# A change to a kernel

A Trainium2 kernel in raw Bass. Each change is traced through the code before it is run; then its result is given, and at the end why.

## The inputs

From the reference program:

~~~python
D_MODEL = 2048
BATCH = 1
SEQ = 256
DEPTH = 2
GRID_W = 64
CTX_LEN = 256
HEAD_DIM = 128
Q_BLOCK = 128
ROPE_BASE = 10000.0
EPS = 1e-6
NEG_INF = -1e30
A_HEADS = 8
A_QK_DIM = 64
A_V_DIM = 128
B_HEADS = 8
B_KV_HEADS = 2
WINDOW = 128
NBAND = (WINDOW + Q_BLOCK - 1) // Q_BLOCK
PAD = NBAND * Q_BLOCK
BAND = (2 * NBAND + 1) * Q_BLOCK
C_HEADS = 8
C_KV_HEADS = 2
D_HEADS = 8
D_Q_RANK = 512
D_KV_RANK = 256
D_NOPE = 128
D_ROPE = 64
D_V = 128
A_Q = A_HEADS * 2 * A_QK_DIM
A_K = A_HEADS * 2 * A_QK_DIM
A_V = A_HEADS * A_V_DIM
A_IN = A_Q + A_K + A_V
B_Q = B_HEADS * HEAD_DIM
B_K = B_KV_HEADS * HEAD_DIM
B_V = B_KV_HEADS * HEAD_DIM
B_IN = B_Q + B_K + B_V
C_Q = C_HEADS * HEAD_DIM
C_K = C_KV_HEADS * HEAD_DIM
C_V = C_KV_HEADS * HEAD_DIM
C_IN = C_Q + C_K + C_V
D_IN = D_Q_RANK + D_KV_RANK + D_ROPE
MIX_WIDTH = A_HEADS * A_V_DIM + B_HEADS * HEAD_DIM
EVEN_IN = A_IN + B_IN + MIX_WIDTH
ODD_IN = C_IN + D_IN + MIX_WIDTH
N_EVEN = (DEPTH + 1) // 2
N_ODD = DEPTH // 2
def setup_inputs(seed=0):
    out = dict(first_inputs(seed))
    for name, value in second_inputs(seed + 1).items():
        if name != "x":
            out[name + "_2"] = value
    return out
def setup_inputs(seed=0):
    import zlib
    import numpy as np
    out = dict(_drawn_inputs(seed))
    spreads = {}
    factors = {'b_mod': 8.0,
     'norm_g': 8.0,
     'final_g': 2.796,
     'a_lam_q1': 8.0,
     'a_lam_k1': 3.128,
     'a_lam_q2': 200.0,
     'a_lam_k2': 3.507,
     'a_sub_g': 8.0,
     'b_sink': 8.0,
     'c_q_g': 8.0,
     'c_k_g': 8.0,
     'd_q_a_g': 8.0,
     'd_kv_a_g': 8.0,
     'd_w_q_b': 4.572,
     'norm_g_2': 3.874,
     'b_mod_2': 3.98,
     'na_rpb_2': 200.0,
     'pool_scale_2': 15.185,
     'rw_w2_2': 8.0,
     'rw_a0_2': 2.677,
     'rw_k_k_2': 158.101,
     'rw_k_a_2': 4.757,
     'rw_lnx_g_2': 64.0,
     'rw_lnx_b_2': 200.0}
    for name, (base, spread) in spreads.items():
        noise = np.random.default_rng([zlib.crc32(name.encode()), seed]).standard_normal(out[name].shape)
        drawn = base * np.exp(spread * noise) if base else spread * noise
        out[name] = jnp.asarray(drawn.astype(out[name].dtype))
    for name, factor in factors.items():
        out[name] = (out[name] * factor).astype(out[name].dtype)
    return out
~~~

## The kernel

This version passes the check below. Parts that the changes do not touch are left out, as marked.

~~~python
import numpy as np
import concourse.bass as bass
from concourse import mybir
from concourse.alu_op_type import AluOpType as ALU
from contextlib import ExitStack
P = 128
D = 2048
KT = D // P
NL = 256
NC = 256
T = NC + NL
COLS = 256
EPS = 1e-6
LNX_EPS = 64e-5
GRID = 64
# ... lines 16 to 18 left out
def rope_tables(dim):
# ... lines 20 to 23 left out
    col = (pos % GRID).astype(np.float32)
    ang = np.concatenate([inv[:, None] * row[None], inv[:, None] * col[None]], 0).astype(np.float32)
# ... lines 26 to 54 left out
        before = (i[:, None] < i[None, :CH]) if d == 0 else (i[:, None] > i[None, :CH])
# ... lines 56 to 69 left out
def resets():
    m = np.ones((P, T), np.float32)
    m[:, ::CH] = 0.0
    return m
def panels(w, cols=None):
    w = np.asarray(w)
    if cols is not None:
        w = w[:, cols]
# ... lines 78 to 86 left out
def lay_out(i):
# ... lines 88 to 91 left out
    a["ng"] = tiled(np.stack([i["norm_g"][0], i["norm_g"][1], i["norm_g_2"][0], i["final_g"], i["final_g_2"]]))
# ... lines 93 to 126 left out
    a["c_mat"] = np.stack([np.eye(P, dtype=np.float32), np.ones((P, P), np.float32), block_ones(64)], 1)
# ... lines 128 to 138 left out
        self.sem, self.n = sem, 0
# ... lines 140 to 147 left out
class Fast:
    def __init__(self, f, kind, j, landed, low, top, sums, b, t, banks, cols, dst, work, same, sums_used, n_sum):
# ... lines 150 to 152 left out
        self.banks, self.cols, self.dst, self.work = banks, cols, dst, work
# ... lines 154 to 159 left out
class Norm:
    def __init__(self, tiles, n, cols, out, g, sq, r, banks):
        self.tiles, self.n, self.cols, self.out, self.g = tiles, n, cols, out, g
        self.sq, self.r, self.banks = sq, r, banks
def spread(counts, n):
    total, ends, done, at = sum(counts), [0] * n, 0, 0
# ... lines 166 to 172 left out
def build(nc, A, out):
# ... lines 174 to 177 left out
    with ctx:
        def sb(name, shape):
            return ctx.enter_context(nc.sbuf_tensor(name, shape, f32))
        def sem(name):
            return ctx.enter_context(nc.semaphore(name))
        spill = nc.dram_tensor("x_aside", (P, KT, NL), f32, kind="Internal").ap()
        xl = sb("x_latent", [P, KT, NL])
        xc = sb("x_context", [P, KT, NC])
# ... lines 186 to 189 left out
        ident, ones, head_ones = (mats[:, n, :] for n in range(3))
# ... lines 191 to 193 left out
        gain2 = sb("gain2", [P, KT])
# ... lines 195 to 199 left out
        ng = sb("ng", [P, KT, 5])
# ... lines 201 to 209 left out
        ps = ctx.enter_context(nc.psum_tensor("ps", [P, 8, 512], f32))
# ... lines 211 to 217 left out
        WK = 13440
# ... lines 219 to 224 left out
        lsq = z(WK, 2, 512)
        lacc = z(WK + 1024, 512)
        lr = z(WK + 1536, 512)
        lr2 = z(WK + 2048, 512)
# ... lines 229 to 235 left out
        xlf = xl[:, :, :].rearrange("p a t -> p (a t)")
# ... lines 237 to 245 left out
        s_pass = sem("s_pass")
        s_evac = [sem("s_evac0"), sem("s_evac1")]
        s_mrows = sem("s_mrows")
        s_mrow = sem("s_mrow")
        s_mcol = sem("s_mcol")
        s_mod = sem("s_mod")
        s_lsq = sem("s_lsq")
        s_lsu = sem("s_lsu")
        s_lacc = sem("s_lacc")
        s_lsum = sem("s_lsum")
# ... lines 256 to 261 stand in the diff
        s_dve = sem("s_dve")
        s_cexp = sem("s_cexp")
        s_cond = sem("s_cond")
        s_sq = sem("s_sq")
        s_sqused = sem("s_sqused")
        s_ms = sem("s_ms")
        s_rms = sem("s_rms")
        s_normed = sem("s_normed")
        s_rot = sem("s_rot")
        s_roped = sem("s_roped")
        s_sc = sem("s_sc")
# ... lines 273 to 455 left out
        for at, (name, j) in enumerate(ring):
# ... lines 457 to 524 left out
        for hd in range(8):
            for q in range(4):
                nk = NC if q < 2 else T
# ... lines 528 to 532 left out
        for hd in range(8):
            for q in range(4):
                nk = NC if q < 2 else T
# ... lines 536 to 541 left out
        for hd in range(8):
            for q in range(2):
                cols = slice(q * P, (q + 1) * P)
                g = hd // 4
                unit("c", nk=T, scale=P ** -0.5, out=y256[:, hd, cols], sets=[[(q_c[:, hd, cols], k_c[:, g, :])]],
                     v=[v_c[:, t, g * P:(g + 1) * P] for t in range(4)])
                unit("d", nk=T, scale=192 ** -0.5, out=y256[:, 8 + hd, cols],
                     sets=[[(qn[:, hd, cols], kn[:, hd, :]), (qp[:, hd // 2, cols], kpeh[:, hd % 2, :])]],
                     v=[v_d[:, t, hd * P:(hd + 1) * P] for t in range(4)])
        for pair in range(8):
            for q, hd in ((0, 2 * pair), (0, 2 * pair + 1), (1, 2 * pair), (1, 2 * pair + 1)):
                cols, r = slice(q * P, (q + 1) * P), 64 * (hd % 2)
                unit("n", nk=T, scale=64 ** -0.5, out=y256[r:r + 64, hd // 2, cols], dv=64, vrow=r,
                     pair_out=y256[:, hd // 2, cols],
                     bias=rpb[:, 2 - 2 * q:6 - 2 * q, hd, :], mask="bias",
                     sets=[[(q_n[r:r + 64, hd // 2, cols], k_n[r:r + 64, hd // 2, :])]],
# ... lines 558 to 576 left out
        def head_units(tiles, gs, sq, r, banks):
            return [Norm(tiles=[t], n=P, cols=T, out=[t], g=[g], sq=sq, r=r, banks=banks) for t, g in zip(tiles, gs)]
# ... lines 579 to 584 left out
        norm("d1", [Norm(tiles=[cq[:, t, :] for t in range(4)], n=512, cols=NL, out=[cq[:, t, :] for t in range(4)],
                         g=[dg[:, t:t + 1] for t in range(4)], sq=z(6656, 4, 512), r=z(8704, 2, 512), banks=(5,))])
        norm("d2", [Norm(tiles=[ckv[:, t, :] for t in range(2)], n=256, cols=T, out=[ckv[:, t, :] for t in range(2)],
# ... lines 588 to 598 left out
        def pair_view(t, n):
            return t[:, n, :].rearrange("p (a t) -> p a t", t=T)[:, :, NC:T]
        rope_units("a", [pair_view(qk_a, n) for n in range(8)], 64)
        rope_units("b", [pair_view(q_b, n) for n in range(4)] + [pair_view(k_b, 0)], 128)
        rope_units("c", [q_c[:, 2 * n:2 * n + 2, :] for n in range(4)] + [k_c[:, :, NC:T]], 128)
        rope_units("dk", [kpe[:, :, NC:T]], 64)
# ... lines 605 to 649 left out
        def half_rows(hf):
            return slice(64 * hf, 64 * hf + 64)
# ... lines 652 to 660 left out
        late_t = [h[:, 2 * n:2 * n + 2, 0:NC] for n in range(3)]
# ... lines 662 to 667 left out
        lsq3, lacc3, lr3 = z(15296, 2, NL), z(15808, NL), z(16064, NL)
        def quarters(x, hk):
            return x[:, 0:hk, 0:P], x[:, 0:hk, P:NL], x[:, hk:2 * hk, 0:P], x[:, hk:2 * hk, P:NL]
        h_parts = quarters(h[:, :, NC:T], 8)
        h_sums = h[:, 0:8, 0:P], h[:, 0:8, P:NC], h[:, 8:16, P:NC], h[:, 8:16, 0:P]
        y_parts = [quarters(y256[:, 8 * b:8 * b + 8, :], 4) for b in range(3)]
        y_sums = []
        for b, at in enumerate((0, 10240, 15296)):
# ... lines 676 to 692 left out
        def add_fast(kind, j, landed, low, top, sums, b, t, banks, cols, dst, work, same, sums_used, pool=False):
            n_sum[0] += 0 if pool else 1
            fasts.append(Fast(len(fasts), kind, j, landed, low, top, sums, b, t, banks, cols, dst, work, same, sums_used,
# ... lines 696 to 771 left out
        def _(sp):
# ... lines 773 to 798 left out
            sp.dma_start(xl[:, :, :], A["x"]).then_inc(s_x0l, 16)
# ... lines 800 to 813 left out
            for n in fetch_order:
                slot, after, src, cols = loads[n]
# ... lines 816 to 822 left out
                for half in range(2):
                    sp.dma_start(fast_slots[slot][:, half * cols:half * cols + cols], src[:, half * cols:half * cols + cols])\
                        .then_inc(s_gw[slot], 16)
            for n in range(4):
                sp.wait_ge(s_out, 4 * (n + 1))
                sp.dma_start(out[:, 4 * n:4 * n + 4, :], xl[:, 4 * n:4 * n + 4, :]).then_inc(s_end, 16)
            sp.wait_ge(s_end, 16 * 4)
        @block.gpsimd
        def _(pool):
            loads = [(cond, A["cond"], s_first), (sel, A["c_sel"], s_small), (bmod, A["bmod"], s_small), (ng, A["ng"], s_small),
                     (mats[:, 0:3, :], A["c_mat"], s_small), (rope, A["c_rope"], s_const),
                     (hg, A["hg"], s_const), (dg, A["dg"], s_const), (rwp, A["rwp"], s_const)]
            for dst, src, landed in loads:
                pool.dma_start(dst[tuple(slice(None) for _ in dst.shape)], src).then_inc(landed, 16)
            pool.dma_start(sink[:, :], A["sink"].broadcast_to([P, 8])).then_inc(s_const, 16)
            pool.dma_start(lamv[:, :, :], A["lam"].rearrange("(o a) b -> o a b", o=1).broadcast_to([P, 4, 64]))\
# ... lines 839 to 844 left out
            pool.dma_start(xl[:, :, :], A["x"]).then_inc(s_x, 16)
# ... lines 846 to 851 left out
            pool.dma_start(spill, xl[:, :, :]).then_inc(s_spill, 16)
# ... lines 853 to 866 left out
            for it in range(8):
# ... lines 868 to 872 left out
                for n in range(20):
                    if n >= 8:
                        pool.wait_ge(s_pp, 20 * it + n - 7)
                    tt(am[:, n % 8, :, :, :], dsb[:, :, n % 4, :, :],
                       lvm[:, n // 4:n // 4 + 1, :].rearrange("p (a b) t -> p a b t", a=1).broadcast_to([P, 2, 2, CH]),
# ... lines 878 to 885 left out
                for d in range(2):
                    tt(fas[:, d, :].rearrange("p (c t) -> p c t", t=CH), far[:, d, 0, :].rearrange("p (c t) -> p c t", t=CH),
                       dprev[:, d, :].rearrange("p (c o) -> p c o", o=1).broadcast_to([P, 8, CH]), ALU.mult)
                for d in range(2):
                    last = tt(frs[:, d, :].rearrange("p (c t) -> p c t", t=CH),
                              far[:, d, 1, NC:T].rearrange("p (c t) -> p c t", t=CH),
                              dprev[:, d, 4:8].rearrange("p (c o) -> p c o", o=1).broadcast_to([P, 4, CH]), ALU.mult)
# ... lines 893 to 904 left out
            pool.dma_start(xl[:, :, :], spill).then_inc(s_x2, 16)
        CONST = 16 * 6
        @block.tensor
        def _(pe):
# ... lines 909 to 938 left out
            def mod_cols(m):
# ... lines 940 to 942 left out
                for n in range(2):
                    last = nc.tensor.transpose(ps[:, col_bank(m), COLS + n * P:COLS + (n + 1) * P],
                                               mrow[:, m % 2, n * P:(n + 1) * P], ident)
                last.then_inc(s_mcol, 1)
            def sources(s, j):
                if s.src is None:
                    return [h[:, k, (0 if s.kind in ("cm", "tm") else NC):T] for k in range(KT)]
# ... lines 950 to 1011 left out
            def head_sum(name, n):
# ... lines 1013 to 1015 left out
                for k in range(len(u.tiles)):
                    pe.wait_ge(s_sq, q + k + 1)
                    mm(ps[:, norm_bank(u, i), 0:u.cols], ones, u.sq[:, (q + k) % u.sq.shape[1], 0:u.cols], start=(k == 0),
                       stop=(k == len(u.tiles) - 1)).then_inc(s_sqused, 1)
            def attend(name, beside, also=lambda i: None):
# ... lines 1021 to 1023 left out
                for i in range(n + 3):
# ... lines 1025 to 1031 left out
                    elif i < n:
# ... lines 1033 to 1038 left out
                        for si, ops in enumerate(u.sets):
                            bank = 2 + si if len(u.sets) == 2 else 2 + g % 2
                            for k, (a, b) in enumerate(ops):
                                last = mm(ps[:, bank, 0:u.nk], a, b, start=(k == 0), stop=(k == len(ops) - 1))
# ... lines 1043 to 1045 left out
                    if 2 <= i <= n + 1:
# ... lines 1047 to 1050 left out
                        for t in range(u.nk // P):
                            last = nc.tensor.transpose(ps[:, 4, t * P:(t + 1) * P], e_b[:, g % 2, 0, t * P:(t + 1) * P], ident)
# ... lines 1053 to 1078 left out
            def rw_passes(it, xs):
                for x in xs:
# ... lines 1081 to 1090 left out
                    for k in range(KT):
                        halves.wait(m, k)
                        last = mm(to, halves.rows(k)[:, m * P:(m + 1) * P], h[:, k, NC * n:T],
# ... lines 1094 to 1099 left out
            def late_passes(panels, each):
                for c in panels:
# ... lines 1102 to 1108 left out
                    for n in range(2):
                        for k in range(KT):
                            halves.wait(n, k)
                            last = mm(ps[:, LATE_BANK[c], n * NL:(n + 1) * NL], halves.rows(k)[:, n * P:(n + 1) * P], h[:, k, NC:T],
# ... lines 1113 to 1142 left out
            def rw_blocks(it):
                for x in range(2):
                    for tok in range(4):
                        for d in range(2):
                            for hf in range(2):
                                for hd in range(2):
                                    c = slice(tok * P + 64 * hf, tok * P + 64 * hf + 64)
# ... lines 1150 to 1153 left out
            def rw_transpose(it, q):
                src = kvs[:, 1, :] if q == 0 else fbk[:, (q - 1) % 2, (q - 1) // 2, :]
                for t in range(4):
                    last = nc.tensor.transpose(ps[:, 7, t * P:(t + 1) * P], src[:, t * P:(t + 1) * P], ident)
                last.then_inc(s_tr, 1)
            def rw_keys(it, hd):
                for tok in range(4):
                    for d in range(2):
                        for hf in range(2):
                            c = slice(tok * P + 64 * hf, tok * P + 64 * hf + 64)
# ... lines 1164 to 1167 left out
            def rw_reads(it, hd):
                for x in range(2):
                    for tok in range(2):
                        for d in range(2):
                            for hf in range(2):
                                c = slice(NC + tok * P + 64 * hf, NC + tok * P + 64 * hf + 64)
# ... lines 1174 to 1178 left out
            def turn(it, n):
# ... lines 1180 to 1185 left out
                for hd in range(2):
                    last = nc.tensor.transpose(ps[:, 7, hd * P:(hd + 1) * P],
                                               xx[:, 0, n % 4, hd, :, :].rearrange("p d t -> p (d t)"), ident)
# ... lines 1189 to 1255 left out
            def rw_own(i, last_start):
                for d, (tok, hf) in enumerate(steps(i)):
                    r = half_rows(hf)
                    for hd in range(2):
                        last = mm(ps[r, 7, 64 * hd:64 * hd + 64], mak[r, tok, hd, d, :], btk[r, 0, tok, half_rows(hd)],
                                  start=(hd == 0), stop=last_start, skip_group_check=True)
                return last
            def rw_out_state(i, d, first):
                tok, hf = steps(i)[d]
                c0 = (tok - 2) * P + 64 * hf
                for hd in range(2):
                    mm(ps[half_rows(hd), 4, c0:c0 + 64], state[:, d, half_rows(hd)], frs[:, d, c0:c0 + 64],
                       start=first, stop=False, skip_group_check=True)
            def rw_out_own(i, d):
                tok, hf = steps(i)[d]
                c0, r = (tok - 2) * P + 64 * hf, half_rows(hf)
                for hd in range(2):
                    mm(ps[half_rows(hd), 4, c0:c0 + 64], us_[r, half_rows(hd)], mr[r, 0, tok - 2, hd, d, :],
                       start=False, stop=False, skip_group_check=True)
                    last = mm(ps[half_rows(hd), 4, c0:c0 + 64], btk[r, 0, tok, half_rows(hd)], mr[r, 1, tok - 2, hd, d, :],
                              start=False, stop=True, skip_group_check=True)
                return last
            def rw_recur(it, passes=iter(()), feed=None):
# ... lines 1279 to 1284 left out
                for d in range(2):
                    mm(ps[:, 5 + d, 0:P], ident, zeros, start=True, stop=True)
                for i in range(8):
                    ds = steps(i)
                    if i >= 1:
# ... lines 1290 to 1292 left out
                        for d, (tok, hf) in enumerate(ds):
                            last = mm(ps[half_rows(hf), 7, 0:P], fas[:, d, tok * P + 64 * hf:tok * P + 64 * hf + 64],
                                      state[:, d, :], start=False, stop=True, skip_group_check=True)
# ... lines 1296 to 1337 left out
            def product(F, n):
                f = F.f
                (a11, a12, _, a22), (s1, s2, s3, s4), (b11, _, b21, b22), (t1, t2, t3, t4) = F.a, F.s, F.b, F.t
                left, right, bank = ((a11, b11, 0), (s2, t2, 1), (s3, t3, 2), (s1, t1, 3), (a12, b21, 0), (a22, t4, 2),
# ... lines 1342 to 1378 left out
                for tb in range(2 if F.kind in ("a_v", "n_v") else 1):
                    for k in range(F.hk):
                        if F.kind in ("a_v", "n_v"):
                            c = slice(tb * P, tb * P + P)
                            last = mm(ps[:, F.banks[bank], c], right[:, k, c], left[:, k, :], start=(n < 4 and tb == 0 and k == 0),
                                      stop=(k == F.hk - 1), skip_group_check=True)
                        else:
                            last = mm(ps[:, F.banks[bank], 0:F.cols], left[:, k, :], right[:, k, :], start=(n < 4 and k == 0),
                                      stop=(k == F.hk - 1), skip_group_check=True)
                        if n == 4 and tb == 0 and k == 0 and f < merge_from:
                            last.then_inc(s_half[ring_slot[place[F.kind, F.j]]], 1)
                last.then_inc(s_prod, 1)
            def fast_panel(name, j, between=lambda n: None):
                F = by_panel[name, j]
                for n in range(7):
                    product(F, n)
                    if n == 0 and mod_before(name, j) is not None:
                        mod_cols(mod_before(name, j))
                    between(n)
                if mod_after(name, j) is not None and (name, j) != ("wo0", 7):
                    mod_rows(mod_after(name, j))
# ... lines 1400 to 1405 stand in the diff
                        pe.wait_ge(s_wlow[b], 16)
                        pe.wait_ge(s_wtop[b], 16)
                pe.wait_ge(s_hc, k + 1)
                pe.wait_ge(s_hl, k + 1)
                for c in cs:
                    rows = (low_slots if k < 8 else top_slots)[7 + c // 2][:, k % 8 * COLS + c % 2 * P:k % 8 * COLS + c % 2 * P + P]
                    last = mm(ps[:, c, :], rows, h[:, k, :], start=(k == 0), stop=(k == KT - 1))
                    if k == KT - 1:
                        last.then_inc(s_front, 1)
            pe.wait_ge(s_cond, 1)
# ... lines 1416 to 1418 left out
            for e in range(2):
                for n in range(2):
                    last = mm(ps[:, 4 + e, 0:NL], ones, facc[e][:, n * NL:(n + 1) * NL], start=(n == 0), stop=(n == 1))
# ... lines 1422 to 1455 left out
            pe.wait_ge(s_bias, 16)
            attend("b", beside("b"), lambda i: head_sum("a", 7) if i == 1 else None)
            run(project("gate0", [4]))
            evacuated(passes_to("gate0"))
            for j in range(5, 8):
                fast_panel("gate0", j)
            quarters_taken(by_panel["gate0", 7])
            run(project("wo0", [0], gates="gate0"))
            evacuated(passes_to("wo0"))
            for j in range(1, 8):
# ... lines 1466 to 1475 stand in the diff
                if n >= 1:
                    head_sum("c1", n - 1)
            run(value)
            pe.wait_ge(s_hc, 2 * KT)
            value = project("c_k")
            run(value, 8)
            head_sum("c1", 3)
            run(value)
            value = project("c_v")
            run(value, 8)
# ... lines 1486 to 1498 left out
            evacuated(passes_to("d_v"))
            pe.wait_ge(s_roped, rope_base["dq"] + 2)
            pe.wait_ge(s_kpe, 2)
            attend("d", beside("d"))
            run(project("gate1", range(4, 8)))
            value = project("wo1", gates="gate1")
            run(value, KT)
            pe.wait_ge(s_lacc, 14 + 7)
            for n in range(2):
                last = mm(ps[:, 5, 0:NL], ones, lacc2[:, n * NL:(n + 1) * NL], start=(n == 0), stop=(n == 1))
# ... lines 1509 to 1518 stand in the diff
            for j in range(4):
                fast_panel("n_k", j)
            for j in range(N_FAST):
                fast_panel("n_v", j)
            quarters_taken(by_panel["n_v", N_FAST - 1])
            run(project("n_v", range(N_FAST, 4)))
            evacuated(passes_to("n_v"))
            attend("n", beside("n"))
            def pooled(n):
                g = n % 4
# ... lines 1529 to 1562 left out
                rw_recur(it, rw_passes(it + 2, (0, 1)) if it < 6 else late_passes([[0, 1], [3, 4]][it - 6], 2),
                         it + 1 if it < 7 else None)
            rw_mean(7)
            pe.wait_ge(s_lgate, 4)
            product(fasts[merge_from], 0)
            rw_variance(7)
            pe.wait_ge(s_lgate, 5)
            for n in range(1, 7):
                product(fasts[merge_from], n)
            pe.wait_ge(s_yc, 16)
            for F in fasts[merge_from + 1:]:
# ... lines 1574 to 1582 stand in the diff
            def mod_copy(m):
                act.wait_ge(s_mrows, m + 1)
                if m >= 2:
                    act.wait_ge(s_mcol, m - 1)
                f(mrow[:, m % 2, :], ps[:, 7, 0:COLS], ACT.Copy).then_inc(s_mrow, 1)
            def take(name, js=None):
                s = segs[name]
                for j in js if js is not None else range(s.n):
                    for n in range(s.nt):
                        q = pass_no[name, j, n]
                        act.wait_ge(s_pass, q + 1)
# ... lines 1594 to 1611 left out
            def residual_squares(name, sums, parts, js=range(8)):
                s = segs[name]
                for t in range(2 * js[0], 2 * js[-1] + 2):
# ... lines 1615 to 1617 left out
                    if t == 0 and sums[1] > 0:
                        act.wait_ge(s_lsum, sums[1])
                    if t >= 3:
                        act.wait_ge(s_lacc, sums[0] + t - 2)
                    for c, (x, scaled) in enumerate(parts):
                        o = (lacc if t == 0 else lsq[:, t % 2, :])[:, c * NL:(c + 1) * NL]
                        if scaled:
                            last = f(o, x[:, t, :], ACT.Square, scale=ng[:, t, 3:4])
# ... lines 1626 to 1631 left out
            def layer_root(n, c0, c1, r=lr):
                act.wait_ge(s_lms, n)
                f(r[:, c0:c1], r[:, c0:c1], ACT.Sqrt).then_inc(s_lrt, 1)
            def shift(l, t, who, e):
                act.wait_ge(s_hs, e + 1)
                v = h[:, t, 0:NC] if who == 1 else h[:, t, NC:T]
                f(v, v, ACT.Identity, bias=modc[:, l, t, who:who + 1]).then_inc(s_hc if who == 1 else s_hl, 1)
# ... lines 1639 to 1657 left out
            def square(name, n):
                u, q = norms[name][n], norm_sq[name][n]
                depth = u.sq.shape[1]
                for k, t in enumerate(u.tiles):
                    if q + k >= depth:
                        act.wait_ge(s_sqused, q + k - depth + 1)
                    f(u.sq[:, (q + k) % depth, 0:u.cols], t, ACT.Square).then_inc(s_sq, 1)
            def root(name, n):
                u, i = norms[name][n], norm_base[name][n]
                r = u.r[:, i % 2, 0:u.cols]
                act.wait_ge(s_ms, i + 1)
                f(r, r, ACT.Sqrt).then_inc(s_rms, 1)
            def attend(name, beside, also=lambda i: None):
# ... lines 1671 to 1673 left out
                for i in range(n + 3):
# ... lines 1675 to 1677 left out
                    if i < n:
# ... lines 1679 to 1682 left out
                        for si in range(len(u.sets)):
                            bank = 2 + si if len(u.sets) == 2 else 2 + g % 2
                            src = ms_b[:, g % 2, 0:u.nk] if u.mask is not None else ps[:, bank, 0:u.nk]
# ... lines 1686 to 1726 left out
            def rw_decays(it, d):
# ... lines 1728 to 1732 left out
                f(far[:, d, 1, NC:T], incl[:, NC:T], ACT.Exp, scale=-DECAY)
# ... lines 1734 to 1801 left out
            def keep_first(F):
# ... lines 1803 to 1805 left out
                f(F.work[0], ps[:, F.banks[0], 0:F.cols], ACT.Copy).then_inc(s_m1, 1)
            def part(F, n):
                v = ps[:, F.banks[n], 0:F.cols]
# ... lines 1809 to 1834 left out
            def first_squares(j):
                for t in (2 * j, 2 * j + 1):
# ... lines 1837 to 1839 left out
                    f(lsq[:, t % 2, 0:NC], xc[:, t, :], ACT.Square)
                    f(lsq[:, t % 2, NC:T], xl[:, t, :], ACT.Square).then_inc(s_lsq, 1)
# ... lines 1842 to 1854 left out
            for m in range(16):
                for p in FIRST_TILES.get(m - 1, ()):
                    for t in (2 * p, 2 * p + 1):
                        for who in (1, 0):
                            shift(0, t, who, e)
                            e += 1
                mod_copy(m)
                if m == 0:
                    layer_root(1, 0, 512)
            for p in FIRST_TILES[15]:
                for t in (2 * p, 2 * p + 1):
                    for who in (1, 0):
                        shift(0, t, who, e)
# ... lines 1868 to 1914 left out
                act.wait_ge(s_c11, F.f + 1)
                f(gate_t, gate_c, ACT.Tanh, scale=0.5).then_inc(s_gtanh, 1)
            run(residual_squares("wo0", (0, 0), [(xc, False), (xl, False)], [0]))
            f(warm[:, :], sel[:, 0:1], ACT.Sqrt)
            for j in range(1, 8):
                F = by_panel["wo0", j]
                keep_first(F)
                if j >= 2:
                    first_squares(j - 1)
                first_quarter(F)
# ... lines 1925 to 1931 stand in the diff
                    e += 1
                if who == 0:
                    copy_after("wo0", 7)
            def query_square(n):
                b, q = pass_no["c_q", n, 1] % 2, pass_no["c_q", n, 1]
                act.wait_ge(s_evac[b], q // 2 + 1)
                act.wait_ge(s_evac[1 - b], (q - 1) // 2 + 1)
                square("c1", n)
            value = take("c_q")
            for n in range(4):
# ... lines 1942 to 1994 left out
            for n in range(8):
                next(value)
                if n >= 3:
                    act.wait_ge(s_lacc, 14 + n - 2)
                f(lacc2 if n == 0 else lsq2[:, n % 2, :], xcf[:, 512 * n:512 * (n + 1)], ACT.Square).then_inc(s_lsq, 1)
            run(value)
            for t, _ in enumerate(residual_squares("wo1", (14 + 7, 2), [(xl, False), (xl, True)])):
                if t == 0:
                    layer_root(3, 0, NL, lrc)
                if 2 <= t <= 9:
# ... lines 2005 to 2012 stand in the diff
            copy_after("wo1", 7)
            run(take("n_q"))
            for name, js in (("n_k", range(4)), ("n_v", range(N_FAST))):
                for j in js:
                    keep_first(by_panel[name, j])
                    first_quarter(by_panel[name, j])
                    copy_after(name, j)
            run(take("n_v", range(N_FAST, 4)))
            attend("n", beside("n", take))
            run(gate_tanh("gate_n", range(3)))
# ... lines 2023 to 2041 left out
            def squares(j):
                for t in (2 * j, 2 * j + 1):
# ... lines 2044 to 2046 left out
                    f(lacc3 if t == 0 else lsq3[:, t % 2, :], xl[:, t, :], ACT.Square).then_inc(s_lsq, 1)
# ... lines 2048 to 2051 left out
                if j >= 1:
                    keep_first(by_panel["mg", j])
                first_quarter(by_panel["mg", j])
                other_quarters(by_panel["mg", j])
                keep_first(by_panel["br", j])
                first_quarter(by_panel["br", j])
            for j in range(8):
                keep_first(by_panel["out", j])
                if j == 0:
                    f(warm[:, :], sel[:, 0:1], ACT.Sqrt)
                if j >= 1:
# ... lines 2063 to 2069 stand in the diff
            done = Count(s_dve)
            def link(ins):
                ins.then_inc(done.sem, 1)
                done.n += 1
                dve.wait_ge(done.sem, done.n)
            def mod_add(m):
                l, panel = mod_panel(m)
                dve.wait_ge(s_mcol, m + 1)
                out = modc[:, l, 2 * panel:2 * panel + 2, :]
                groups = ps[:, col_bank(m), COLS:2 * COLS].rearrange("p (a g t) -> p a t g", a=2, g=4)
                link(v_.reduce_sum(out, groups[:, :, 0:2, :], X))
                v_.tensor_tensor(out, out, bmod[:, 2 * panel:2 * panel + 2, l:l + 1].broadcast_to([P, 2, 2]), ALU.add)\
                    .then_inc(s_mod, 1)
                if 8 <= panel < 16:
                    t = 2 * (panel - 8)
                    dve.wait_ge(s_mod, m + 1)
                    link(v_.scalar_tensor_tensor(gain[:, t:t + 2, :], modc[:, l, KT + t:KT + t + 2, :], 1.0,
                                                 ng[:, t:t + 2, l:l + 1].broadcast_to([P, 2, 2]), ALU.add, ALU.mult))
# ... lines 2088 to 2099 left out
            def h_tile(l, t, who, r):
                x, v = (xc, h[:, t, 0:NC]) if who == 1 else (xl, h[:, t, NC:T])
                v_.scalar_tensor_tensor(v, x[:, t, :], gain[:, t, who:who + 1], r, ALU.mult, ALU.mult).then_inc(s_hs, 1)
            def head_mean(name, n):
# ... lines 2104 to 2107 left out
                v_.tensor_scalar(u.r[:, i % 2, 0:u.cols], ps[:, norm_bank(u, i), 0:u.cols], 1.0 / u.n, EPS, ALU.mult, ALU.add)\
                    .then_inc(s_ms, 1)
            def head_scale(name, n):
                u, i = norms[name][n], norm_base[name][n]
                r = u.r[:, i % 2, 0:u.cols]
                dve.wait_ge(s_rms, i + 1)
                link(v_.reciprocal(r, r))
# ... lines 2115 to 2117 left out
            def rope_apply(name, n):
# ... lines 2119 to 2122 left out
                cos = rope[:, c:c + 1, :].broadcast_to([P, a, NL])
                sin = rope[:, c + 1:c + 2, :].broadcast_to([P, a, NL])
# ... lines 2125 to 2129 left out
            def attend(name, beside, also=lambda i: None):
# ... lines 2131 to 2133 left out
                for i in range(n + 3):
                    if i < n:
                        u, g = us[i], u0 + i
                        s = st[:, g % 2, :]
                        bank = 2 + g % 2
# ... lines 2139 to 2141 left out
                        if u.mask is not None:
                            m = ms_b[:, g % 2, :]
                            link(v_.tensor_scalar(m[:, 0:NC], ps[:, bank, 0:NC], u.scale, None, ALU.mult))
                            if u.mask == "bias":
                                mask = u.bias
                                mv = m[:, NC:T].rearrange("p (a b) -> p a b", b=64)
                                pv = ps[:, bank, NC:T].rearrange("p (a b) -> p a b", b=64)
                            else:
                                mask, mv, pv = u.mask, m[:, NC:T], ps[:, bank, NC:T]
# ... lines 2151 to 2160 left out
                        else:
                            link(v_.reduce_max(s[:, 0:1], ps[:, bank, 0:u.nk], X))
# ... lines 2163 to 2167 left out
                    if 1 <= i <= n:
# ... lines 2169 to 2173 left out
                        link(v_.reciprocal(s[:, 8:8 + k], s[:, 4:4 + k]))
# ... lines 2175 to 2216 left out
            def residual(name, l, sums, parts, js=range(8)):
                s = segs[name]
                for t in range(2 * js[0], 2 * js[-1] + 2):
# ... lines 2220 to 2222 left out
                    for x, c, who in parts:
                        last = v_.scalar_tensor_tensor(x[:, t, :], ps[:, q % 2, c:c + NL], modc[:, l, 2 * KT + t, who:who + 1],
# ... lines 2225 to 2228 left out
                    if t >= 2:
# ... lines 2230 to 2232 left out
                        cols = sums[2]
                        v_.tensor_tensor(lacc[:, 0:cols], lacc[:, 0:cols], lsq[:, (t - 1) % 2, 0:cols], ALU.add)\
                            .then_inc(s_lacc, 1)
                    yield
            def layer_mean(n, src, cols, r=lr):
                dve.wait_ge(s_lsum, n)
                v_.tensor_scalar(r[:, 0:cols], src, 1.0 / D, EPS, ALU.mult, ALU.add).then_inc(s_lms, 1)
# ... lines 2240 to 2254 left out
            def rw_features(it):
# ... lines 2256 to 2265 left out
                v_.reciprocal(sqt[:, 0:256], sqt[:, 0:256])
                yield
                link(v_.reciprocal(sqt[:, 256:512], sqt[:, 256:512]))
# ... lines 2269 to 2271 left out
                for d in range(2):
# ... lines 2273 to 2286 left out
                    else:
                        sv = sqt.rearrange("p (c t) -> p c t", t=CH)
                        link(v_.tensor_tensor(xfac[:, 0, :].rearrange("p (c t) -> p c t", t=CH),
                                              sv[:, :, CH - 1:CH].broadcast_to([P, 8, CH]), sv, ALU.subtract))
# ... lines 2291 to 2298 left out
                    if d == 0:
                        v_.tensor_copy(ksum, kd[:, NC:T])
                    else:
                        v_.tensor_tensor(ksum, ksum, kd[:, NC:T], ALU.add)
# ... lines 2303 to 2307 left out
                    last = v_.tensor_tensor(far[:, d, 1, NC:T], far[:, d, 1, NC:T], rs, ALU.mult)
# ... lines 2309 to 2314 left out
                v_.tensor_tensor(bonus[it % 2], ps[:, 2, 0:NL], kvs[:, 1, NC:T], ALU.mult).then_inc(s_bon, 1)
# ... lines 2316 to 2329 left out
            def rw_readout(it):
                dve.wait_ge(s_nrm2, it + 1)
                link(v_.reciprocal(yq, yq))
# ... lines 2333 to 2336 left out
            def rw_invert(it):
# ... lines 2338 to 2341 left out
                def reads(hd):
                    dve.wait_ge(s_rr, 2 * it + 2 - hd)
                    v_.tensor_tensor(mr[:, :, :, hd, :, :].rearrange("p x k d t -> p (x k) d t"),
                                     ps[:, 2 if hd else 1, :].rearrange("p (k d t) -> p k d t", d=2, t=64),
                                     chunkm[:, :, 1, :].rearrange("p (o d) t -> p o d t", o=1).broadcast_to([P, 4, 2, 64]),
# ... lines 2347 to 2350 left out
                for hd in range(2):
                    last = v_.tensor_tensor(xx[:, 0, :, hd, :, :].rearrange("p k d t -> p k (d t)"),
                                            ps[:, 5 + hd, :].rearrange("p (k t) -> p k t", t=2 * CH),
                                            lv0.rearrange("p (o t) -> p o t", o=1).broadcast_to([P, 4, 2 * CH]), ALU.mult)
                link(last)
                for tok in range(4):
                    v = xx[:, 0, tok, :, :, :].rearrange("p h d t -> p (h d) t")
                    v_.tensor_tensor(v, v, eye64.rearrange("p (o t) -> p o t", o=1).broadcast_to([P, 4, CH]), ALU.add)\
# ... lines 2359 to 2367 left out
                for hd in range(2):
                    dve.wait_ge(s_ak, 2 * it + hd + 1)
                    v_.tensor_tensor(mak[:, :, hd, :, :], ps[:, 2 if hd else 1, :].rearrange("p (k d t) -> p k d t", d=2, t=64),
                                     chunkm[:, :, 0, :].rearrange("p (o d) t -> p o d t", o=1).broadcast_to([P, 4, 2, 64]),
# ... lines 2372 to 2413 left out
            def tee(b, t, rows=slice(None), done=None):
# ... lines 2415 to 2443 left out
            def part(F, n):
                return tiled_part(F, ps[:, F.banks[n], 0:F.cols])
            def common(F):
# ... lines 2447 to 2451 left out
                link(v_.tensor_tensor(a, ps[:, F.banks[1], 0:F.cols], m, ALU.add))
                dve.wait_ge(s_prod, 7 * F.f + 3)
                v_.tensor_tensor(b, ps[:, F.banks[2], 0:F.cols], a, ALU.add).then_inc(s_u3, 1)
# ... lines 2455 to 2491 left out
            link(v_.reciprocal(condt[:, :, :], condt[:, :, :]))
# ... lines 2493 to 2503 left out
            v_.tensor_scalar(lr[:, 0:NL], ps[:, 4, 0:NL], 1.0 / D, EPS, ALU.mult, ALU.add)
            v_.tensor_scalar(lr[:, NL:T], ps[:, 5, 0:NL], 1.0 / D, EPS, ALU.mult, ALU.add).then_inc(s_lms, 1)
            for m in range(16):
                mod_add(m)
                if m == 0:
                    dve.wait_ge(s_lrt, 1)
                    link(v_.reciprocal(lr, lr))
                for p in FIRST_TILES.get(m, ()):
                    for t in (2 * p, 2 * p + 1):
                        h_tile(0, t, 1, lr[:, 0:NL])
                        h_tile(0, t, 0, lr[:, NL:T])
# ... lines 2515 to 2562 left out
            run(residual("wo0", 0, (16, 0, T), [(xc, 0, 1), (xl, NC, 0)], [0]))
            for j in range(1, 8):
                F = by_panel["wo0", j]
                fast_panel(F, by_panel["wo0", j + 1] if j < 7 else None)
                dve.wait_ge(s_c11, F.f + 1)
                dve.wait_ge(s_c12, F.f + 1)
                for t in (2 * j, 2 * j + 1):
                    for x, c, who in ((xc, 0, 1), (xl, NC, 0)):
                        at = (t % 2) * T + c
                        last = v_.scalar_tensor_tensor(x[:, t, :], wo_c[:, at:at + NL], modc[:, 0, 2 * KT + t, who:who + 1],
                                                       x[:, t, :], ALU.mult, ALU.add)
                    last.then_inc(s_xr, 1)
                for t in (2 * j, 2 * j + 1):
                    dve.wait_ge(s_lsq, 16 + t)
# ... lines 2577 to 2588 stand in the diff
                if n < 3:
                    head_mean("c1", n + 1)
                head_scale("c1", n)
            run(adds("c_k"))
            for n in range(2):
                head_mean("c2", n)
            for n in range(2):
                head_scale("c2", n)
            for r in (0, 1):
                rope_apply("c", r)
            run(adds("c_v"))
# ... lines 2600 to 2627 left out
                if n >= 1:
                    v_.tensor_tensor(lacc2, lacc2, lsq2[:, n % 2, :], ALU.add).then_inc(s_lacc, 1)
            run(value)
            for t, _ in enumerate(residual("wo1", 1, (40, 14 + 7, T), [(xl, 0, 0)])):
                if t == 0:
                    layer_mean(2, ps[:, 5, 0:NL], NL, lrc)
                if t == 7:
                    link(v_.tensor_tensor(gain2[:, :], gain[:, :, 0], ng[:, :, 3], ALU.mult))
                if t == 1:
                    dve.wait_ge(s_lrt, 3)
                    link(v_.reciprocal(lrc, lrc))
# ... lines 2639 to 2657 stand in the diff
            run(tee(h0_parts, h0_sums, done=s_th))
            n_first = by_panel["n_k", 0].f
            run(sums(fasts[n_first]))
            for f in range(n_first, merge_from):
                fast_panel(fasts[f], fasts[f + 1] if f < merge_from - 1 else None)
            run(adds("n_v", range(N_FAST, 4)))
            dve.wait_ge(s_bias, 16 * 3)
            bv = rpb.rearrange("p a b c -> p (a b) c")
            link(v_.tensor_tensor(bv, bv, cmask.rearrange("p (o c) -> p o c", o=1).broadcast_to([P, 96, GRID]), ALU.add))
            attend("n", beside("n", adds))
            dve.wait_ge(s_mod, 72)
            link(v_.tensor_scalar(modc[:, 2, 2 * KT:, :], modc[:, 2, 2 * KT:, :], 0.5, None, ALU.mult))
            def pooled(n):
# ... lines 2671 to 2675 left out
                else:
                    scale = rwp[:, 2 * g:2 * g + 2, 0:1].broadcast_to([P, 2, NL])
# ... lines 2678 to 2719 left out
            late = tee(m_parts, m_sums, rows=slice(6, 8), done=s_tm)
            mgs, brs, outs = ([by_panel[kind, j] for j in range(n)] for kind, n in (("mg", 24), ("br", 24), ("out", 8)))
            for j in range(24):
# ... lines 2723 to 2740 left out
                if j == 23:
                    dve.wait_ge(s_md, 21)
                    run(tee(m_parts, m_sums, rows=slice(0, 6)))
# ... lines 2744 to 2752 left out
            for j in range(8):
# ... lines 2754 to 2761 left out
                third(F)
                second(F)
                dve.wait_ge(s_c11, F.f + 1)
                dve.wait_ge(s_c12, F.f + 1)
                for t in (2 * j, 2 * j + 1):
                    v_.scalar_tensor_tensor(xl[:, t, :], cb[:, j % 2, (t % 2) * NL:(t % 2 + 1) * NL],
                                            modc[:, 2, 2 * KT + t, 0:1], xl[:, t, :], ALU.mult, ALU.add).then_inc(s_xr, 1)
                for t in (2 * j, 2 * j + 1):
                    if t >= 2:
                        dve.wait_ge(s_lsq, 56 + t)
# ... lines 2772 to 2782 stand in the diff
    from concourse.bass_utils import run_bass_kernel_spmd
    arrays = lay_out({k: np.asarray(v) for k, v in inputs.items()})
    nc = bacc.Bacc("TRN2", target_bir_lowering=False, num_devices=1)
    aps = {k: nc.dram_tensor(f"in_{k}", v.shape, mybir.dt.float32, kind="ExternalInput").ap() for k, v in arrays.items()}
    out = nc.dram_tensor("out", (P, KT, NL), mybir.dt.float32, kind="ExternalOutput").ap()
    build(nc, aps, out)
    r = run_bass_kernel_spmd(nc, [{f"in_{k}": v for k, v in arrays.items()}], core_ids=[0])
    got = r.results[0]["out"]
    return np.ascontiguousarray(got.transpose(1, 0, 2).reshape(D, NL).T)[None]
~~~

## The check

Each version is built for the chip and then run in the instruction-level simulator with its race detector on. The run must end, and the outputs must be finite and agree with the reference within bounds. A version can fail by a data race, a semaphore race, a deadlock, NaN or inf, wrong values, a read of memory that it has not written, or a refusal by the build. The simulator fills memory that was never written with NaN and refuses most reads of bytes that still belong to an earlier tile.

## Change 1, to the kernel above

~~~diff
--- before.py
+++ after.py
@@ -256,6 +256,8 @@
         s_lms = sem("s_lms")
         s_lrt = sem("s_lrt")
         s_hs = sem("s_hs")
+        s_lrec = sem("s_lrec")
+        s_lbc = sem("s_lbc")
         s_x1 = sem("s_x1")
         s_rwp = sem("s_rwp")
         s_rwe = sem("s_rwe")
@@ -1400,6 +1402,15 @@
             def quarters_taken(F):
                 pe.wait_ge(s_c11, F.f + 1)
                 pe.wait_ge(s_c12, F.f + 1)
+            def token_sums(bank, n, squares, start, stop):
+                for c in range(n):
+                    last = mm(ps[:, bank, c:c + 1], squares[:, c * P:(c + 1) * P], ones[:, 0:1], start=start and c == 0, stop=stop,
+                              skip_group_check=True)
+                return last
+            def spread_roots(bank, cols):
+                for at, col in cols:
+                    last = mm(ps[:, bank, at:at + P], col.broadcast_to([P, P]), ident, start=True, stop=True)
+                last.then_inc(s_lbc, 1)
             def front_tile(k, cs=range(4)):
                 if k == 0:
                     for b in (7, 8):
@@ -1466,10 +1477,13 @@
                 fast_panel("wo0", j)
             quarters_taken(by_panel["wo0", 7])
             pe.wait_ge(s_lacc, 14)
-            mm(ps[:, 4, :], ones, lacc, start=True, stop=False)
+            token_sums(4, 4, lacc, True, False)
             pe.wait_ge(s_lsq, 32)
-            mm(ps[:, 4, :], ones, lsq[:, 1, :], start=False, stop=True).then_inc(s_lsum, 1)
+            token_sums(4, 4, lsq[:, 1, :], False, True).then_inc(s_lsum, 1)
             mod_rows(mod_after("wo0", 7))
+            pe.wait_ge(s_lrec, 1)
+            spread_roots(6, [(n * P, lr[:, n:n + 1]) for n in (2, 3)])
+            spread_roots(6, [(n * P, lr[:, n:n + 1]) for n in (0, 1)])
             value = project("c_q", layer=1)
             for n in range(4):
                 run(value, 32)
@@ -1509,10 +1523,13 @@
             last.then_inc(s_lsum, 1)
             run(value)
             pe.wait_ge(s_lacc, 14 + 7 + 14)
-            mm(ps[:, 4, :], ones, lacc, start=True, stop=False)
+            token_sums(4, 4, lacc, True, False)
             pe.wait_ge(s_lsq, 56)
-            mm(ps[:, 4, :], ones, lsq[:, 1, :], start=False, stop=True).then_inc(s_lsum, 1)
+            token_sums(4, 4, lsq[:, 1, :], False, True).then_inc(s_lsum, 1)
             mod_rows(mod_after("wo1", 7))
+            pe.wait_ge(s_lrec, 2)
+            spread_roots(6, [(n * P, lr2[:, n:n + 1]) for n in range(2)])
+            spread_roots(6, [(NL + n * P, lr[:, n:n + 1]) for n in range(2)])
             run(project("n_q", layer=2))
             pe.wait_ge(s_hc, 3 * KT)
             evacuated(passes_to("n_q"))
@@ -1574,9 +1591,11 @@
                 for n in range(7):
                     product(F, n)
             pe.wait_ge(s_lacc, 14 + 7 + 14 + 14)
-            mm(ps[:, 4, 0:NL], ones, lacc3, start=True, stop=False)
+            token_sums(4, 2, lacc3, True, False)
             pe.wait_ge(s_lsq, 72)
-            mm(ps[:, 4, 0:NL], ones, lsq3[:, 1, :], start=False, stop=True).then_inc(s_lsum, 1)
+            token_sums(4, 2, lsq3[:, 1, :], False, True).then_inc(s_lsum, 1)
+            pe.wait_ge(s_lrec, 3)
+            spread_roots(5, [(n * P, lr3[:, n:n + 1]) for n in range(2)])
         @block.scalar
         def _(act):
             f = nc.scalar.activation
@@ -1925,7 +1944,7 @@
                 if j < 7:
                     copy_after("wo0", j)
             first_squares(7)
-            layer_root(2, 0, 512)
+            layer_root(2, 0, 4)
             for who in (0, 1):
                 for t in range(KT):
                     shift(1, t, who, e)
@@ -2005,8 +2024,8 @@
                     for tile in (2 * t - 4, 2 * t - 3):
                         shift(2, tile, 1, e)
                         e += 1
-            layer_root(5, 0, NL, lr2)
-            layer_root(5, 0, NL)
+            layer_root(5, 0, 2, lr2)
+            layer_root(5, 0, 2)
             for t in range(KT):
                 shift(2, t, 0, e)
                 e += 1
@@ -2063,7 +2082,7 @@
                     squares(j - 1)
                 first_quarter(by_panel["out", j])
             squares(7)
-            layer_root(6, 0, NL, lr3)
+            layer_root(6, 0, 2, lr3)
         @block.vector
         def _(dve):
             v_ = nc.vector
@@ -2577,12 +2596,13 @@
                     if t >= 3:
                         dve.wait_ge(s_lacc, t - 2)
                     v_.tensor_tensor(lacc, lacc, lsq[:, (t - 1) % 2, :], ALU.add).then_inc(s_lacc, 1)
-            layer_mean(1, ps[:, 4, :], T)
+            layer_mean(1, ps[:, 4, 0:4], 4)
             dve.wait_ge(s_lrt, 2)
+            v_.reciprocal(lr[:, 0:4], lr[:, 0:4]).then_inc(s_lrec, 1)
             for who, cols in ((0, slice(NL, T)), (1, slice(0, NL))):
-                link(v_.reciprocal(lr[:, cols], lr[:, cols]))
+                dve.wait_ge(s_lbc, 1 + who)
                 for t in range(KT):
-                    h_tile(1, t, who, lr[:, cols])
+                    h_tile(1, t, who, ps[:, 6, cols])
             run(adds("c_q"))
             head_mean("c1", 0)
             for n in range(4):
@@ -2639,19 +2659,22 @@
                 if 2 <= t <= 9:
                     for tile in (2 * t - 4, 2 * t - 3):
                         h_tile(2, tile, 1, lrc)
-            layer_mean(3, ps[:, 4, 0:NL], NL)
-            link(v_.tensor_scalar(lr2[:, 0:NL], ps[:, 4, NL:T], 1.0 / D, None, ALU.mult))
-            v_.scalar_tensor_tensor(lr2[:, 0:NL], lr[:, 0:NL], EPS, lr2[:, 0:NL], ALU.mult, ALU.add).then_inc(s_lms, 1)
+            layer_mean(3, ps[:, 4, 0:2], 2)
+            link(v_.tensor_scalar(lr2[:, 0:2], ps[:, 4, 2:4], 1.0 / D, None, ALU.mult))
+            dve.wait_ge(s_lms, 4)
+            v_.scalar_tensor_tensor(lr2[:, 0:2], lr[:, 0:2], EPS, lr2[:, 0:2], ALU.mult, ALU.add).then_inc(s_lms, 1)
             dve.wait_ge(s_lrt, 4)
-            link(v_.reciprocal(lr2[:, 0:NL], lr2[:, 0:NL]))
+            v_.reciprocal(lr2[:, 0:2], lr2[:, 0:2])
+            dve.wait_ge(s_lrt, 5)
+            v_.reciprocal(lr[:, 0:2], lr[:, 0:2]).then_inc(s_lrec, 1)
+            dve.wait_ge(s_lbc, 3)
             for t in range(KT):
-                v_.scalar_tensor_tensor(h[:, t, NC:T], xl[:, t, :], gain2[:, t:t + 1], lr2[:, 0:NL], ALU.mult, ALU.mult)\
+                v_.scalar_tensor_tensor(h[:, t, NC:T], xl[:, t, :], gain2[:, t:t + 1], ps[:, 6, 0:NL], ALU.mult, ALU.mult)\
                     .then_inc(s_hs, 1)
             mod_add(mod_before("n_q", 0))
-            dve.wait_ge(s_lrt, 5)
-            link(v_.reciprocal(lr[:, 0:NL], lr[:, 0:NL]))
+            dve.wait_ge(s_lbc, 4)
             for t in range(KT):
-                last = v_.scalar_tensor_tensor(xl[:, t, :], xl[:, t, :], ng[:, t, 3:4], lr[:, 0:NL], ALU.mult, ALU.mult)
+                last = v_.scalar_tensor_tensor(xl[:, t, :], xl[:, t, :], ng[:, t, 3:4], ps[:, 6, NL:T], ALU.mult, ALU.mult)
             last.then_inc(s_x1, 1)
             dve.wait_ge(s_hc, 3 * KT)
             dve.wait_ge(s_hl, 3 * KT)
@@ -2772,11 +2795,12 @@
                         if t >= 3:
                             dve.wait_ge(s_lacc, 14 + 7 + 14 + t - 2)
                         v_.tensor_tensor(lacc3, lacc3, lsq3[:, (t - 1) % 2, :], ALU.add).then_inc(s_lacc, 1)
-            layer_mean(4, ps[:, 4, 0:NL], NL, lr3)
+            layer_mean(4, ps[:, 4, 0:2], 2, lr3)
             dve.wait_ge(s_lrt, 6)
-            link(v_.reciprocal(lr3, lr3))
+            v_.reciprocal(lr3[:, 0:2], lr3[:, 0:2]).then_inc(s_lrec, 1)
+            dve.wait_ge(s_lbc, 5)
             for t in range(KT):
-                v_.scalar_tensor_tensor(xl[:, t, :], xl[:, t, :], ng[:, t, 4:5], lr3, ALU.mult, ALU.mult)\
+                v_.scalar_tensor_tensor(xl[:, t, :], xl[:, t, :], ng[:, t, 4:5], ps[:, 5, 0:NL], ALU.mult, ALU.mult)\
                     .then_inc(s_out, 1)
 def kernel(**inputs):
     import concourse.bacc as bacc
~~~

### Trace

1. The diff, hunk by hunk.
 - Two semaphores appear, `s_lrec` and `s_lbc`.
 - PE gains `token_sums` (N=1 products into columns of a bank) and `spread_roots` (a column broadcast against `ident` into 128 columns, one `s_lbc` per call).
 - PE after wo0: bank 4 holds 4 columns, then a wait on `s_lrec` 1 and two spreads into bank 6.
 - PE after wo1: bank 4 again, `s_lrec` 2, spreads of `lr2` to 6[0:256] and `lr` to 6[256:512].
 - PE at the end: bank 4 with 2 columns, `s_lrec` 3, one spread to 5[0:256].
 - ACT: `layer_root` widths become 4, 2, 2, 2.
 - DVE after wo0, wo1 and out: narrow means and reciprocals, `s_lrec` increments, `s_lbc` waits, and PSUM operands in place of `lr`, `lr2`, `lr3`.

2. Is the sum mathematically the same? `mm(ps[:, bank, c:c+1], squares[:, c*P:(c+1)*P], ones[:, 0:1])` has K=128 partitions, M=128 tokens, N=1. It puts the sum over partitions for token c·128+i at partition i, column c. For c=0 of the first call, `start=True` clears the bits of bank 4 on all four quadrants, as the Trainium skill's PSUM page describes for `first_mm`. For c=1..3 the bits are clear, so the write overwrites and sets. The second call, all `start=False`, finds bits set on columns 0..3 and adds. Last trip c=3 with `stop=True` carries `s_lsum`; matmuls complete in order. The values are right, at every one of the three sites.

3. Is the spread right? Output row i, column j is sum over k of col[k]·ident[k,j] = col[j], for every i. For n=2, `at`=256, so 6[256+j] is lr[j,2], the root for token 256+j, which is latent token j. The DVE pair `(0, slice(NL, T))` reads 256:512 for who=0 after `s_lbc` 1, and that first call covers n=2,3. Who=1 reads 0:256 after `s_lbc` 2, from n=0,1. The order matches.

4. Semaphore counts. `s_lms`: the opening gives 1, `layer_mean(1)` 2, `layer_mean(2)` 3, `layer_mean(3)` 4, the `lr2` line 5, `layer_mean(4)` 6. ACT waits 2, 3, 5, 5, 6. `s_lrt`: 1, 2, 3, then lr2 4, lr 5, lr3 6; DVE waits 2, 3, 4, 5, 6. `s_lrec` gets 1, 2, 3, one producer each. `s_lbc` gets 1, 2 then 3, 4 then 5, and DVE waits 1+who, 3, 4, 5. All agree.

5. Same-engine dependences on DVE. `layer_mean(3)` writes lr[0:2] and the `lr2` line reads it; `dve.wait_ge(s_lms, 4)` orders that. The `lr2` scaling is linked before its re-use. `v_.reciprocal(lr2[:, 0:2], ...)` carries no increment; the following `lr` reciprocal carries `s_lrec`, and PE reads both. ScalarE/VectorE queues are strict FIFO by the Trainium skill's PSUM page, and the second op has its own wait on `s_lrt` 5 between. The opening `lr` pair, two writes with only the second incrementing `s_lms` before ACT reads both, is ordered by the same queue. Nothing is left open here.

6. The `lr2` content: `ps[:, 4, 2:4]` is the token sum of `lsq` columns 256..511, the parts entry `(xl, True)`, scaled by ng. Columns 0:2 are the unscaled part. `lr2 = lr*EPS + mean` is per token and keeps its formula. lr[:, 0:2] then gives two columns, and the spreads use n=0,1 with `NL + n * P`. Correct.

7. Are operands legal? `h_tile` takes x from SBUF and one tensor from PSUM with `gain` as a pointer scalar; one PSUM tensor input is allowed. The PSUM operand starts at fp32 offsets and lies within one bank. PE reads `lr` from SBUF with zero step along the free dimension as its stationary operand; partition comes from dim 0 with its ordinary step. The Trainium skill does not forbid a zero step there. How `mm` treats a one-column moving operand lies in left-out lines.

8. Bank 6 before the spreads: could an earlier reader remain? PE waits on `s_lrec`, which follows `s_lrt`; ACT's `layer_root` stands after all its quarter reads, and DVE's reciprocal after all its own. So both engines have finished earlier bank 6 reads. The same chain serves bank 5 at the end.

9. Bank 6 after the wo0 spreads: `head_sum("c1", n)` waits `s_sq`, raised by `query_square`, which ACT runs after all 32 shifts. Shift 32 waits for all `s_hs`, so every PSUM read by `h_tile` is over. That closes.

10. After wo1: DVE reads 6[256:512] in 16 ops after `mod_add(mod_before("n_q", 0))`. PE meanwhile runs `project("n_q")`, including `mod_cols` into `col_bank(m)` columns 256:512, then `fast_panel("n_k", 0)`. If `col_bank` were 6 there, values would be clobbered. Its definition is left out, and so is that of `F.banks`. Later products need sums that DVE forms in `tee(... done=s_th)`, after the `xl` loop. This cannot be settled from the printed lines.

11. Do two engines meet in one bank? After wo0 the two `spread_roots(6, ...)` calls follow each other with no wait. `s_lbc` 1 releases DVE to read 6[256:512] while PE writes 6[0:256]. After wo1 the halves are swapped the same way. The addresses are disjoint and no byte is contested, so an address-based detector sees nothing. By the Trainium skill's PSUM page the collision on silicon goes by bank and quadrant, disjoint columns included, so a detector by bank would object. The printed code does not show which granularity applies. The layout that packs `COLS` halves beside other content, `mod_rows` in 7[0:256] and columns at `COLS + n * P`, hints at half-bank sharing but proves nothing.

12. Deadlock? PE at `s_lrec` 1 needs DVE, which needs `s_lsum` (issued earlier by PE) and ACT's root, which needs only `s_lms`. `mod_rows` precedes the wait; its copy by ACT comes later, after who=0 shifts, which need `s_lbc` 1 from PE, issued without that copy. After wo1, `mod_add` waits on `s_mcol` from n_q, while `s_lbc` 4 is already issued. At the end, `s_lrec` 3 leads to `s_lbc` 5 and then `s_out`. No cycle.

13. Weighing. Arithmetic, counts, bits and same-engine waits all close. The leading fault, possible rather than proved, is step 11: PE writing one half of bank 6 while DVE reads the other, a bank conflict if judged by bank. Second is the hidden bank choice of step 10, giving a race or wrong values. The riskiest access that does close is the late overwrite of bank 6, closed by ACT's `query_square` following all shifts. The forecast is a pass, with a data race as the main alternative.

Verdict before the run: it passes the check (chance of passing: 61 in 100).

### Result

The version failed with a data race.

~~~text
PsumBankConflict: PSUM bank conflict (core 0): DVE READ(ps) and the earlier PE WRITE(ps) both use PSUM bank 6, partitions 0-31, and nothing orders them: the earlier instruction is PE instruction #3130 and engine DVE is only synchronized with PE instructions through #3128.
Prior Instruction I-5316 :  PE Matmult out=[dt.float32@ps_set+3200:[[4096, 128], [1, 128]]] in=[dt.float32@mats_set:[[640, 128], [1, 128]], dt.float32@zone_set+14977:[[17536, 128], [0, 128]]] start_tensor_calc=True stop_tensor_calc=True tile_size=(128, 128) tile_position=(0, 0)  update:S[s_lbc]++1
Current Instruction I-25627 : DVE TensorScalarPtr wait:S[s_lbc]>=1 out=[dt.float32@h_set+256:[[8192, 128], [1, 256]]] in=[dt.float32@x_latent_set:[[4096, 128], [1, 256]], dt.float32@gain_set:[[32, 128], [1, 1]], dt.float32@ps_set+3328:[[4096, 128], [1, 256]]] op0=AluOpType.mult reverse0=False op1=AluOpType.mult reverse1=False apply_transpose=False is_tensor_scalar_addr=False is_scalar_tensor_tensor=True is_tensor_tensor_scan=False negate_second_output=False  update:S[s_hs]++1
~~~

## Trying a fix

Step 11: PE instruction #3130, the second `spread_roots`, writes bank 6 columns 0:256 while DVE, released by `s_lbc` 1 through #3128, reads 256:512. The wo1 pair repeats this after `s_lbc` 3. DVE must await both spreads: counts 2 and 4; both halves stay in place.

~~~diff
--- before.py
+++ after.py
@@ -2601,5 +2601,5 @@
             v_.reciprocal(lr[:, 0:4], lr[:, 0:4]).then_inc(s_lrec, 1)
             for who, cols in ((0, slice(NL, T)), (1, slice(0, NL))):
-                dve.wait_ge(s_lbc, 1 + who)
+                dve.wait_ge(s_lbc, 2)
                 for t in range(KT):
                     h_tile(1, t, who, ps[:, 6, cols])
@@ -2668,5 +2668,5 @@
             dve.wait_ge(s_lrt, 5)
             v_.reciprocal(lr[:, 0:2], lr[:, 0:2]).then_inc(s_lrec, 1)
-            dve.wait_ge(s_lbc, 3)
+            dve.wait_ge(s_lbc, 4)
             for t in range(KT):
                 v_.scalar_tensor_tensor(h[:, t, NC:T], xl[:, t, :], gain2[:, t:t + 1], ps[:, 6, 0:NL], ALU.mult, ALU.mult)\
~~~

Each pair of spreads now ends before DVE's first read of bank 6. PE issues both without waiting for DVE in between, so counts 2 and 4 arrive and no cycle forms. The last site has one spread and needs nothing. The remaining risk is step 10: `col_bank` or the `n_k` banks, both left out, may also use bank 6 during the `xl` loop, giving a second conflict or wrong values. Chance of passing: 66 in 100.

The patched version passed the check.

The pass confirms that with counts 2 and 4 DVE's bank 6 reads are ordered after both spreads; it was not run on a chip. The wait at 4 after `wo1` was not tested alone. "Writes bank 6 columns 0:256" fits the second call; #3130 itself writes 128:256. The patch cures the fault. It gives up the overlap of one spread with reads of the other, and leaves the later `s_lbc` 4 wait redundant.

## Why change 1 failed

The rule is that PE and DVE may not use one PSUM bank on the same partitions unordered, even at disjoint columns. It comes from the Trainium skill's PSUM page, which states the hazard per bank and 32-partition quadrant.

Before the change `h_tile` and the two loops after `wo1` read `lr` and `lr2` from SBUF, so these operands touched no PSUM bank.

A chip can be harmed: overlapping accesses raise `PSUM_COLLISION` and can corrupt the read.

The trace in hindsight. Step 11 found the exact pair, then went wrong in leaving it unsettled: "no byte is contested, so an address-based detector sees nothing" and "The printed code does not show which granularity applies." The check names a data race without a granularity, but the PSUM page, which the step cites, says the hazard goes by bank and quadrant. The two adjacent calls and the wait on `s_lbc` 1 were all printed, so step 13 should have ranked the fault as missing order on every schedule, not as "possible rather than proved".

Step 5 holds under this check: the patched version keeps the `lr2` reciprocal without an increment, ahead of the `lr` reciprocal that raises `s_lrec`. The `s_lrt` 5 wait adds nothing to that order, since it shows only that ACT's root is done; the order rests on the queue and on the later reciprocal's increment.

Step 10's suspicion did not come true: the patched version still reads the `xl` roots from bank 6 and passes, with neither a conflict nor wrong values there. The left-out bank choices themselves remain unseen.

To carry over. When a change makes an engine read or write part of a PSUM bank, check that every access by another engine to that bank in the same quadrants is ordered with it, a write still to come after a partial semaphore count included. Disjoint columns do not make the pair safe.
